# Finer hand-offs at the start of the merge pipeline: the first unit of turned activations and the first two weight pieces pass between ScalarE, VectorE and TensorE in smaller parts

A Trainium2 kernel in raw Bass, reviewed for correctness before it was run.

## The reference

~~~python
import math
import jax, jax.numpy as jnp
from jax import lax
import numpy as np
D_MODEL = 2048
BATCH = 1
SEQ = 512
DEPTH = 1
A_HEADS = 8
A_HEAD_DIM = 64
A_V_DIM = 2 * A_HEAD_DIM
A_WIDTH = A_HEADS * A_V_DIM
B_HEADS = 8
B_Q_LORA = 512
B_KV_LORA = 512
B_NOPE = 128
B_ROPE = 64
B_V_DIM = 128
B_WIDTH = B_HEADS * B_V_DIM
N_BRANCH = 2
ROPE_THETA = 10000.0
NORM_EPS = 1e-6
SUBLN_EPS = 1e-5
Q_BLOCK = 128
A_Q_COLS = A_HEADS * 2 * A_HEAD_DIM
A_K_COLS = A_HEADS * 2 * A_HEAD_DIM
A_V_COLS = A_WIDTH
A_G_COLS = A_WIDTH
B_CQ_COLS = B_Q_LORA
B_CKV_COLS = B_KV_LORA
B_KR_COLS = B_ROPE
B_G_COLS = B_WIDTH
MERGE_COLS = N_BRANCH * D_MODEL
_SIZES = [A_Q_COLS, A_K_COLS, A_V_COLS, A_G_COLS, B_CQ_COLS, B_CKV_COLS, B_KR_COLS, B_G_COLS, MERGE_COLS]
IN_COLS = sum(_SIZES)
SPLIT_POINTS = [int(v) for v in np.cumsum(_SIZES)[:-1]]
kernel_name = "hybrid_diffattn_mla_gated_encoder"
def _rmsnorm(x, g, eps=NORM_EPS):
    xf = x.astype(jnp.float32)
    y = xf * lax.rsqrt(jnp.mean(xf * xf, axis=-1, keepdims=True) + eps)
    return y.astype(x.dtype) * g
def _lambda_init(layer_idx):
    return 0.8 - 0.6 * math.exp(-0.3 * layer_idx)
def _alibi_slopes(n_heads):
    return jnp.asarray([2.0 ** (-8.0 * (h + 1) / n_heads) for h in range(n_heads)], dtype=jnp.float32)
def _rope_cos_sin(pos):
    half = B_ROPE // 2
    inv = ROPE_THETA ** (-jnp.arange(half, dtype=jnp.float32) / half)
    ang = pos.astype(jnp.float32)[..., None] * inv
    return jnp.cos(ang), jnp.sin(ang)
def _apply_rope(t, cos, sin):
    half = t.shape[-1] // 2
    t1 = t[..., :half].astype(jnp.float32)
    t2 = t[..., half:].astype(jnp.float32)
    out = jnp.concatenate([t1 * cos - t2 * sin, t1 * sin + t2 * cos], axis=-1)
    return out.astype(t.dtype)
def _to_blocks(t):
    b, s = t.shape[0], t.shape[1]
    nb = s // Q_BLOCK
    return t.reshape(b, nb, Q_BLOCK, *t.shape[2:]).swapaxes(0, 1)
def _from_blocks(t):
    nb, b = t.shape[0], t.shape[1]
    return t.swapaxes(0, 1).reshape(b, nb * Q_BLOCK, *t.shape[3:])
def _diff_attention(q1, q2, k1, k2, v, pos_f, lam, slopes):
    scale = A_HEAD_DIM ** -0.5
    def one_block(args):
        qb1, qb2, pb = args
        dist = jnp.abs(pb[:, :, None] - pos_f[:, None, :])
        bias = -slopes[None, :, None, None] * dist[:, None]
        s1 = jnp.einsum('bqhd,bkhd->bhqk', qb1, k1).astype(jnp.float32) * scale + bias
        s2 = jnp.einsum('bqhd,bkhd->bhqk', qb2, k2).astype(jnp.float32) * scale + bias
        p = jax.nn.softmax(s1, axis=-1) - lam * jax.nn.softmax(s2, axis=-1)
        return jnp.einsum('bhqk,bkhe->bqhe', p.astype(v.dtype), v)
    out = lax.map(one_block, (_to_blocks(q1), _to_blocks(q2), _to_blocks(pos_f)))
    return _from_blocks(out)
def _mla_attention(q_nope, q_rope, k_nope, k_rope, v):
    scale = (B_NOPE + B_ROPE) ** -0.5
    def one_block(args):
        qn, qr = args
        s = (jnp.einsum('bqhd,bkhd->bhqk', qn, k_nope)
             + jnp.einsum('bqhr,bkr->bhqk', qr, k_rope)).astype(jnp.float32) * scale
        p = jax.nn.softmax(s, axis=-1)
        return jnp.einsum('bhqk,bkhe->bqhe', p.astype(v.dtype), v)
    out = lax.map(one_block, (_to_blocks(q_nope), _to_blocks(q_rope)))
    return _from_blocks(out)
def setup_inputs(seed: int = 0) -> dict:
    key = jax.random.key(seed)
    ks = jax.random.split(key, 20)
    f32 = jnp.float32
    nrm = lambda k, shape, fan_in: jax.random.normal(k, shape, f32) * (fan_in ** -0.5)
    gain = lambda k, shape: 1.0 + 0.02 * jax.random.normal(k, shape, f32)
    x = jax.random.normal(ks[0], (BATCH, SEQ, D_MODEL), f32)
    offsets = jax.random.randint(ks[1], (BATCH, 1), 0, 1024, dtype=jnp.int32)
    positions = (jnp.arange(SEQ, dtype=jnp.int32)[None, :] + offsets).astype(jnp.int32)
    return {
        "x": x,
        "positions": positions,
        "norm_g": gain(ks[2], (DEPTH, D_MODEL)),
        "w_in": nrm(ks[3], (DEPTH, D_MODEL, IN_COLS), D_MODEL),
        "lam_q1": 0.1 * jax.random.normal(ks[4], (DEPTH, A_HEAD_DIM), f32),
        "lam_k1": 0.1 * jax.random.normal(ks[5], (DEPTH, A_HEAD_DIM), f32),
        "lam_q2": 0.1 * jax.random.normal(ks[6], (DEPTH, A_HEAD_DIM), f32),
        "lam_k2": 0.1 * jax.random.normal(ks[7], (DEPTH, A_HEAD_DIM), f32),
        "a_subln_g": gain(ks[8], (DEPTH, A_V_DIM)),
        "w_oa": nrm(ks[9], (DEPTH, A_WIDTH, D_MODEL), A_WIDTH),
        "q_norm_g": gain(ks[10], (DEPTH, B_Q_LORA)),
        "w_uq": nrm(ks[11], (DEPTH, B_Q_LORA, B_HEADS * (B_NOPE + B_ROPE)), B_Q_LORA),
        "kv_norm_g": gain(ks[12], (DEPTH, B_KV_LORA)),
        "w_ukv": nrm(ks[13], (DEPTH, B_KV_LORA, B_HEADS * (B_NOPE + B_V_DIM)), B_KV_LORA),
        "w_ob": nrm(ks[14], (DEPTH, B_WIDTH, D_MODEL), B_WIDTH),
        "w_out": nrm(ks[15], (DEPTH, D_MODEL, D_MODEL), D_MODEL),
        "final_g": gain(ks[16], (D_MODEL,)),
    }
def reference(x, positions, norm_g, w_in, lam_q1, lam_k1, lam_q2, lam_k2, a_subln_g, w_oa,
              q_norm_g, w_uq, kv_norm_g, w_ukv, w_ob, w_out, final_g):
    b, s, _ = x.shape
    pos_f = positions.astype(jnp.float32)
    slopes = _alibi_slopes(A_HEADS)
    cos, sin = _rope_cos_sin(positions)
    for layer in range(DEPTH):
        lam_init = _lambda_init(layer)
        h = _rmsnorm(x, norm_g[layer])
        proj = h @ w_in[layer]
        aq, ak, av, ag, cq, ckv, kr, bg, mg = jnp.split(proj, SPLIT_POINTS, axis=-1)
        aq = aq.reshape(b, s, A_HEADS, 2, A_HEAD_DIM)
        ak = ak.reshape(b, s, A_HEADS, 2, A_HEAD_DIM)
        av = av.reshape(b, s, A_HEADS, A_V_DIM)
        lam = (jnp.exp(jnp.sum(lam_q1[layer].astype(jnp.float32) * lam_k1[layer].astype(jnp.float32)))
               - jnp.exp(jnp.sum(lam_q2[layer].astype(jnp.float32) * lam_k2[layer].astype(jnp.float32)))
               + lam_init)
        oa = _diff_attention(aq[..., 0, :], aq[..., 1, :], ak[..., 0, :], ak[..., 1, :], av,
                             pos_f, lam, slopes)
        oa = _rmsnorm(oa, a_subln_g[layer], SUBLN_EPS) * (1.0 - lam_init)
        ya = (oa.reshape(b, s, A_WIDTH) * jax.nn.silu(ag)) @ w_oa[layer]
        q = (_rmsnorm(cq, q_norm_g[layer]) @ w_uq[layer]).reshape(b, s, B_HEADS, B_NOPE + B_ROPE)
        kv = (_rmsnorm(ckv, kv_norm_g[layer]) @ w_ukv[layer]).reshape(b, s, B_HEADS, B_NOPE + B_V_DIM)
        q_nope, q_rope = q[..., :B_NOPE], q[..., B_NOPE:]
        k_nope, vb = kv[..., :B_NOPE], kv[..., B_NOPE:]
        q_rope = _apply_rope(q_rope, cos[:, :, None, :], sin[:, :, None, :])
        k_rope = _apply_rope(kr, cos, sin)
        ob = _mla_attention(q_nope, q_rope, k_nope, k_rope, vb)
        yb = (ob.reshape(b, s, B_WIDTH) * jax.nn.silu(bg)) @ w_ob[layer]
        ga, gb = jnp.split(mg, 2, axis=-1)
        merged = jax.nn.sigmoid(ga) * ya + jax.nn.sigmoid(gb) * yb
        x = x + merged @ w_out[layer]
    return _rmsnorm(x, final_g)
_drawn_inputs = setup_inputs
def setup_inputs(seed=0):
    import zlib
    import numpy as np
    out = dict(_drawn_inputs(seed))
    spreads = {}
    factors = {'norm_g': 5.261,
     'lam_k1': 6.959,
     'lam_q2': 7.335,
     'lam_k2': 2.81,
     'a_subln_g': 8.0,
     'q_norm_g': 8.0,
     'kv_norm_g': 8.0,
     'final_g': 2.904}
    for name, (base, spread) in spreads.items():
        noise = np.random.default_rng([zlib.crc32(name.encode()), seed]).standard_normal(out[name].shape)
        drawn = base * np.exp(spread * noise) if base else spread * noise
        out[name] = __import__('jax').numpy.asarray(drawn.astype(out[name].dtype))
    for name, factor in factors.items():
        out[name] = (out[name] * factor).astype(out[name].dtype)
    return out
~~~

## The kernel before

This version passed the check below.

Parts that the change does not touch are left out, as marked.

~~~python
import math
from collections import namedtuple
from contextlib import ExitStack
import concourse.bass as bass
from concourse import mybir
F32 = mybir.dt.float32
F32R = mybir.dt.float32r
I32 = mybir.dt.int32
ALU = mybir.AluOpType
ACT = mybir.ActivationFunctionType
AX_X = mybir.AxisListType.X
P = 128
SEQ, D_MODEL = 512, 2048
TOK = SEQ // P
KT = D_MODEL // P
HEADS = 8
A_DIM, B_NOPE, B_ROPE = 64, 128, 64
LORA = 512
LT = LORA // P
AQ, AK, AV, AG = 0, 1024, 2048, 3072
CQ, CKV, KR, BG, MG = 4096, 4608, 5120, 5184, 6208
A_SCALE = A_DIM ** -0.5
B_SCALE = (B_NOPE + B_ROPE) ** -0.5
LAM_INIT = 0.8 - 0.6 * math.exp(-0.3 * 0)
SLOPE0, SLOPE_RATIO = 2.0 ** (-8.0 / HEADS), 2.0 ** (-8.0 / HEADS)
NORM_EPS, SUBLN_EPS = 1e-6, 1e-5
SLOTS = 4
AHEAD = 2
A_STEPS, C_STEPS, B_STEPS = 6, 8, 4
A_READS = 3
A_READ0 = HEADS * A_READS
C0 = HEADS * A_STEPS
KR_STEP, VB_STEP = 2, 4
C_TURN_AT = (4, 4, 5, 5, 8, 9, 10, 11)
C_TURN_BANK = (2, 3, 4, 5, 2, 3, 2, 3)
C_LO_AT = (2, 2, 2, 3, 4, 4, 5, 5)
VB_COPIES = 2 * 4
B_READS = 3
# ... lines 39 to 41 left out
Y_UNITS = [(0, 0), (1, 0), (0, 1), (1, 1), (2, 0), (2, 1), (3, 0), (3, 1)]
U_STEPS = 4
Y_STEPS = U_STEPS * len(Y_UNITS)
Y_END = Y0 + Y_STEPS
TURN_AT = {13: (0, 1), 14: (2, 3), 17: (4, 5), 18: (6, 7), 25: (8, 9), 26: (10, 11)}
TURN_OUT = (12, 13, 14, 15)
GATED_AT = {2: (8, 9), 3: (12,), 4: (10, 11, 13), 5: (14, 15)}
HALF_T, HALF_K = SEQ // 2, KT // 2
M_GROUPS, GROUP = 5, 1024
OUT_G = M_GROUPS
M_RAW, M_HI = 6, 3
OWN_RAW = 4
V_SPLIT = 4
PASSES = [("V0", 0, range(V_SPLIT)), ("V", 0, range(V_SPLIT, HALF_K)), ("V1", 0, range(V_SPLIT))]
PASSES += [(kind, g, range(HALF_K)) for g in range(M_GROUPS) for kind in ("X", "Y")]
L_STEPS = KT // 4
OUT_PASSES = [("C", OUT_G, range(L_STEPS)), ("X", OUT_G, range(HALF_K)), ("Y", OUT_G, range(HALF_K)),
              ("L", OUT_G, range(L_STEPS))]
MID = 512
# ... lines 61 to 67 left out
def merge_steps():
# ... lines 69 to 76 left out
    for st in steps:
        if st.n == n_merge:
            free = [0] * OWN_RAW + [n_merge + L_STEPS] * (M_RAW - OWN_RAW)
        shared = HALF_K + V_SPLIT <= st.n < n_merge - M_RAW or n_merge + L_STEPS <= st.n < len(steps) - L_STEPS
        slots = range(M_RAW if shared else OWN_RAW)
        if st.n == len(steps) - L_STEPS - 1:
            slots = range(OWN_RAW, M_RAW)
        st.raw = min(slots, key=lambda slot: free[slot])
        turn[st.raw] += 1
        st.landed, st.free_at = 32 * turn[st.raw], free[st.raw]
        free[st.raw] = st.n + 1
        if st.n >= n_merge:
            st.hi = (st.n - n_merge) % M_HI
    steps[-1].hi = M_HI
    return steps, n_merge
MERGE, N_MERGE = merge_steps()
OUT0, N_ALL = N_MERGE, len(MERGE)
MID_SPLIT, MID_END = OUT0 + L_STEPS + HALF_K, OUT0 + L_STEPS + 2 * HALF_K
V_STEPS = HALF_K + V_SPLIT
V_HALF = HALF_K - 1
def end_of(kind, g):
    return max(st.n for st in MERGE if st.kind == kind and st.g == g) + 1
FIRST_END = [end_of("X", g) for g in range(M_GROUPS + 1)]
SECOND_END = [end_of("Y", g) for g in range(M_GROUPS + 1)]
SHARED_END = max(st.n for st in MERGE[:N_MERGE] if st.raw >= OWN_RAW) + 1
LATE_AT = (N_MERGE - 3, N_MERGE - 2)
LOW_FIRST = [V_STEPS, V_STEPS + 1] + FIRST_END[:M_GROUPS] + SECOND_END[:M_GROUPS - 1]
LOW_FIRST += [OUT0 + L_STEPS + i for i in (0, 1, 2, 4)] + [MID_SPLIT, MID_SPLIT + 2]
assert SHARED_END < LATE_AT[0]
UNIT_PAIR = [0, 1, 2, 3, 4, 5, 6, 7, 4, 5, 6, 7, 0, 1, 2, 3]
UNIT_BANK = [2, 3, 4, 5, 6, 7, 4, 5, 6, 7, 4, 5, 6, 7, 4, 5]
EARLY_UNITS = 6
TURN_X_AT = {0: (6,), 1: (7,), 2: (8, 9, 10, 11), 3: (12, 13, 14, 15)}
RAW_AT, SUMS_AT, S12_LO_AT, S34_LO_AT = 4, 5, 6, 7
S12_HI_AT, S34_HI_AT, STORE_A21_AT = 5, 6, 4
C_SQUARE_AT, C_SCALE_AT, C_VAR_AT = (8, 9, 12, 13), (11, 12, 15, 16), (10, 14)
TWO_PI_1 = 6.28125
TWO_PI_2 = 1.93500518798828125e-3
TWO_PI_3 = 2 * math.pi - TWO_PI_1 - TWO_PI_2
GATED_ORDER = [head for step in sorted(GATED_AT) for head in GATED_AT[step]]
HALVED = (0, 3)
def his_by(n):
    return n + 1 + sum(s <= n for s in HALVED)
WARM_UP, WARM_UP_TURN = 20, 2
ROUND_1 = 1.5 * 2.0 ** 23
ROUND_2048 = 1.5 * 2.0 ** 34
PI_DOWN = 3.1415925
FINAL_STORES = [(1, "last", slice(3 * SEQ, 4 * SEQ)), (2, "start", slice(0, MID))]
X_PARTS = [(0, slice(0, D_MODEL // 2)), (0, slice(D_MODEL // 2, D_MODEL)), (1, slice(0, D_MODEL // 2)),
           (1, slice(D_MODEL // 2, D_MODEL)), (2, slice(0, D_MODEL)), (3, slice(0, D_MODEL))]
X_SPLIT = 2
X_HOME = [2, 3, 0, 1]
HALF_PIECE = SEQ
class Piece:
    def __init__(self, first, loop=0, stride=0):
        self.first = first
        self.slot = first % SLOTS
        self.n = loop * stride + first
# ... lines 135 to 146 left out
def hybrid_encoder(nc, x, positions, norm_g, w_in, lam_q1, lam_k1, lam_q2, lam_k2, a_subln_g, w_oa,
                   q_norm_g, w_uq, kv_norm_g, w_ukv, w_ob, w_out, final_g, consts, out):
    ctx = ExitStack()
    with ctx:
        KB = 1024
# ... lines 152 to 154 left out
        def sem(name):
            return ctx.enter_context(nc.semaphore(name))
# ... lines 157 to 272 left out
        duo = [ctx.enter_context(nc.psum_tensor(f"duo{i}", [P, 2 * SEQ], F32)) for i in range(4)]
# ... lines 274 to 280 left out
        c_d = nc.dram_tensor("compressed", (SEQ, 2 * LORA), F32, kind="Internal").ap()
        v_d = nc.dram_tensor("values", (SEQ, HEADS * P), F32, kind="Internal").ap()
        a21_d = nc.dram_tensor("h_part", (P, HALF_K * HALF_T), F32, kind="Internal").ap()
        start_d = nc.dram_tensor("start_columns", (SEQ, MID), F32, kind="Internal").ap()
        sig_d = nc.dram_tensor("gates", (SEQ, 2 * D_MODEL), F32, kind="Internal").ap()
        ACC = bank[0:2]
        SC = bank[2:6]
        TR = bank[6]
        OB = bank[7]
# ... lines 290 to 360 left out
        LOW, HIGH = slice(0, 64), slice(64, P)
        BH = HEADS
        def b_banks(pair):
            return (ACC[1], ACC[0]) if pair[1] == LOW else (ACC[0], ACC[1])
        LAST_PAIR = (HEADS // 2 - 1, HIGH)
        def tile_no(head, t):
            return head * TOK + (t + 1)
        def blocks(own, first_shared, second_shared, st, p0, p1):
            if st.raw >= OWN_RAW:
                return (first_shared, second_shared)[st.raw - OWN_RAW][:, 2 * p0:2 * p1, HALF_T:SEQ]
            return own[:, st.raw, p0 * SEQ:p1 * SEQ].rearrange("p (a b) -> p a b", b=HALF_T)
        def raw_of(st, p0, p1):
            if st.n >= OUT0:
                return blocks(o_raw, o_spare, o_spare2, st, p0, p1)
            return blocks(m_raw, spare, h_raw, st, p0, p1)
        def lo_of(st, p0, p1):
            if st.n >= OUT0:
                return blocks(o_lo, mg_hi, mg_lo, st, p0, p1)
            return blocks(m_lo, h_hi, h_lo, st, p0, p1)
        def hi_of(st, p0, p1):
            own = o_hi[st.hi] if st.n >= OUT0 else m_hi[:, st.hi, :]
            return own[:, p0 * SEQ:p1 * SEQ].rearrange("p (a b) -> p a b", b=HALF_T)
        L_BANK = [6, 7, 0, 1]
# ... lines 384 to 391 left out
        def _(sp):
            def load(piece, parts):
# ... lines 394 to 396 left out
                for dst, src in parts:
                    sp.dma_start(dst, src).then_inc(landed[piece.slot], 16)
            def rows(w, r0, n, col, width):
                return w[0, r0 * P:(r0 + n) * P, bass.ds(col, width)].rearrange("(k p) c -> p k c", p=P)
# ... lines 401 to 451 left out
            def merge_piece(n):
# ... lines 453 to 455 left out
                if st.kind in ("C", "L"):
# ... lines 457 to 459 left out
                    for dst, src in parts:
                        sp.dma_start(dst, src).then_inc(m_in[st.raw], 16)
                    return
                w, col = w_in, CQ
# ... lines 464 to 474 left out
                for dst, src in parts:
                    sp.dma_start(dst, src).then_inc(m_in[st.raw], 16)
            def y_piece(i):
                cb, branch = Y_UNITS[i // U_STEPS]
# ... lines 479 to 508 left out
            for i, (t, cols) in enumerate(X_PARTS):
                if i == X_SPLIT + 2:
                    merge_piece(0)
                    with nc.allow_non_contiguous_dma("gains by partition"):
                        sp.dma_start(g_in, norm_g[0, :].rearrange("(t p) -> p t", p=P)).then_inc(g_in_in, 16)
                    merge_piece(1)
                    merge_piece(2)
# ... lines 516 to 583 left out
            for t in range(TOK):
                for n, part_name, cols in FINAL_STORES:
                    sp.wait_ge(scaled_v, t * 2 + n)
                    part_of = {"last": last_x, "start": start}[part_name]
                    sp.dma_start(out[0, t * P:(t + 1) * P, cols], part_of[:, t, :]).then_inc(stored, 16)
            sp.wait_ge(stored, 16 * TOK * (len(FINAL_STORES) + 1))
        @block.gpsimd
        def _(pool):
# ... lines 592 to 624 left out
        def _(act):
            def split_hi(piece, cols=2 * HALF_PIECE):
                act.wait_ge(landed[piece.slot], (piece.turn + 1) * 32)
                act.activation(w_hi[:, piece.slot, 0:cols], w_raw[:, piece.slot, 0:cols], ACT.Copy
                               ).then_inc(hi_ready, 1)
# ... lines 630 to 682 left out
            def c_hi_of(i):
                act.wait_ge(c_turned, i + 1)
                act.activation(c_hi[:, i, :], bank[C_TURN_BANK[i]][:, :], ACT.Copy,
                               scale=(g_kv, g_q)[i // LT][:, i % LT:i % LT + 1]).then_inc(c_hi_ready, 1)
            def rope_tables():
                act.wait_ge(angle_ready, 1)
                act.activation(sin_t[:, :], cos_t[:, :], ACT.Sin).then_inc(trig_ready, 1)
                act.activation(eg[:, :], cos_t[:, :], ACT.Abs).then_inc(a_chain, 1)
                act.wait_ge(a_chain, 1)
                act.activation(cos_t[:, :], eg[:, :], ACT.Sin, scale=-1.0, bias=half_pi).then_inc(trig_ready, 1)
            def square_x(i):
                t, cols = X_PARTS[i]
# ... lines 695 to 700 left out
                act.activation(square_junk[:, cols], x_tok_in[:, X_HOME[t], cols], ACT.Square,
                               accum_out=total[:, t:t + 1]).then_inc(x_ss_ready, 1)
            def merge_hi(n):
                st = MERGE[n]
                if st.kind in ("X", "Y"):
                    act.wait_ge(m_sum, st.sums)
                else:
                    act.wait_ge(m_in[st.raw], st.landed)
                if n == OUT0:
                    act.wait_ge(y_read, TOK * 7)
                elif n == OUT0 + 1:
                    act.wait_ge(used, Y_END - 2)
                elif n == OUT0 + 2:
                    act.wait_ge(used, Y_END)
                elif n == N_ALL - 1:
                    act.wait_ge(m_used, MID_END)
                elif n >= M_HI:
                    act.wait_ge(m_used, n - (M_HI - 1))
                act.activation(hi_of(st, 0, st.parts), raw_of(st, 0, st.parts), ACT.Copy).then_inc(m_hi_ready, 1)
            def half_hi(n, half):
                st = MERGE[n]
                act.wait_ge(m_in[st.raw], st.landed)
                if n >= M_HI:
                    act.wait_ge(m_used, n - (M_HI - 1))
                act.activation(hi_of(st, 2 * half, 2 * half + 2), raw_of(st, 2 * half, 2 * half + 2), ACT.Copy
                               ).then_inc(m_hi_ready, 1)
            def unit_hi(i):
                act.wait_ge(x_turned, i + 1)
                half = slice(0, HALF_T) if i < 8 else slice(HALF_T, SEQ)
                for j in range(2):
                    k = 2 * UNIT_PAIR[i] + j
                    last = act.activation(h_hi[:, k, half], bank[UNIT_BANK[i]][:, j * HALF_T:(j + 1) * HALF_T], ACT.Copy,
                                          scale=g_in[:, k:k + 1])
                last.then_inc(h_hi_ready, 1)
            def late_hi(j, place=h_place):
                if place.turn:
# ... lines 737 to 779 left out
            def scale_c(t):
                act.wait_ge(c_rstd_ready, t // 2 + 1)
                act.wait_ge(c_squared, 2 * t + 2)
                for j in range(2):
                    part = c_rows[t][:, j * SEQ:(j + 1) * SEQ]
                    act.activation(part, part, ACT.Copy, scale=c_rstd[:, 2 * t + j:2 * t + j + 1]).then_inc(c_scaled, 1)
                act.wait_ge(c_scaled, 2 * t + 2)
                act.dma_start(c_d[t * P:(t + 1) * P, :], c_rows[t][:, :]).then_inc(v_out[t // 2], 16)
# ... lines 788 to 801 left out
            def keep_start(t):
# ... lines 803 to 806 left out
                if t >= 2:
                    act.wait_ge(start_out[t % 2], 16)
                act.activation(o_keep[:, t % 2, :], bank[t][:, :], ACT.Copy).then_inc(v_kept, 1)
                act.wait_ge(v_kept, TOK + VB_COPIES + t + 1)
                act.dma_start(start_d[t * P:(t + 1) * P, :], o_keep[:, t % 2, :]).then_inc(start_out[t % 2], 16)
# ... lines 812 to 836 left out
                if g:
                    act.activation(post_u2[:, :], post_u2[:, :], ACT.Sigmoid).then_inc(g21_ready, 1)
                    act.wait_ge(g21_ready, g)
                block_out(post_u2, g, 1, 0, g21_out)
            def gate22(g):
                act.wait_ge(c22_ready, g + 1)
                act.wait_ge(c12_ready, g + 1)
                if g:
                    act.activation(post_x[:, :], post_x[:, :], ACT.Sigmoid).then_inc(g22_ready, 1)
                    act.wait_ge(g22_ready, g)
                block_out(post_x, g, 1, 1, g22_out)
            act.wait_ge(ones_set, 5)
            act.activation(f_sum[:, 0:1], ones, ACT.Square)
            for i in range(4):
                square_x(i)
            half_hi(0, 0)
            act.wait_ge(g_in_in, 16)
            unit_hi(0)
            half_hi(0, 1)
            for i in range(1, 3):
                unit_hi(i)
            merge_hi(1)
            for i in range(3, EARLY_UNITS):
                unit_hi(i)
            merge_hi(2)
            square_x(4)
            unit_hi(6)
            square_x(5)
            unit_hi(7)
            half_hi(3, 0)
            half_hi(3, 1)
            for i in range(8, 12):
                unit_hi(i)
            merge_hi(4)
            for i in range(12, 16):
                unit_hi(i)
            merge_hi(5)
            act.wait_ge(gains_in, 16 * 3)
            def merge_step(n):
                if n + 1 in FIRST_END:
                    keep_p1(MERGE[n].g)
                if n + AHEAD < N_MERGE:
                    merge_hi(n + AHEAD)
                if n + 1 in SECOND_END:
                    keep_p2(MERGE[n].g)
                if n == STORE_A21_AT:
                    store_a21()
# ... lines 884 to 920 left out
            def logarithm(h):
                act.wait_ge(o_summed, h)
                act.activation(vT[:, :], TR[:, :], ACT.Ln, bias=eps_t, scale=1.0 / P).then_inc(o_log_ready, 1)
            def root(h):
                act.wait_ge(o_log_ready, h)
                act.activation(vT[:, :], vT[:, :], ACT.Exp, scale=-0.5).then_inc(o_rstd_ready, 1)
            def a_step(s, head, cur, prev):
                h = head.h
# ... lines 929 to 1021 left out
            def b_step(s, h, pair, cur, prev):
                H = h + BH
# ... lines 1024 to 1118 left out
            def scale_a(t):
                act.wait_ge(f_rstd_ready, t + 1)
                act.activation(mid[:, t, :], mid[:, t, :], ACT.Copy, scale=f_rstd[:, t:t + 1]).then_inc(scaled_a, 1)
                act.wait_ge(scaled_a, t + 1)
                act.dma_start(out[0, t * P:(t + 1) * P, MID:3 * SEQ], mid[:, t, :]).then_inc(stored, 16)
# ... lines 1124 to 1157 left out
        def _(dve):
# ... lines 1159 to 1163 left out
            def split_lo(piece, cols=2 * HALF_PIECE):
                dve.wait_ge(hi_ready, piece.after(0))
                dve.tensor_tensor(w_lo[:, piece.slot, 0:cols], w_raw[:, piece.slot, 0:cols],
                                  w_hi[:, piece.slot, 0:cols].bitcast(F32), ALU.subtract).then_inc(lo_ready, 1)
            def proj_split_lo(dst, src, n):
                dve.wait_ge(proj_hi, n)
                dve.tensor_tensor(dst[:, 1, :], src[:, :], dst[:, 0, :].bitcast(F32), ALU.subtract
                                  ).then_inc(acc_read, 1)
            def pt_lo(head, t, src):
                dve.wait_ge(pt_hi_ready, tile_no(head, t))
                c = slice((t % 2) * P, (t % 2 + 1) * P)
                dve.tensor_tensor(pt[:, 1, :, c], src[:, :].rearrange("p (k c) -> p k c", k=TOK),
                                  pt[:, 0, :, c].bitcast(F32), ALU.subtract).then_inc(pt_lo_ready, 1)
            def max_a(head, t, first):
                n = tile_no(head, t)
# ... lines 1179 to 1193 left out
            def norm_a(head, t):
# ... lines 1195 to 1205 left out
                dve.scalar_tensor_tensor(e[:, t % 2, 0, :], e[:, t % 2, 0, :], rs[:, b:b + 1], e[:, t % 2, 1, :],
                                         ALU.mult, ALU.subtract).then_inc(p_ready, 1)
            def max_b(head, t):
                n = tile_no(head, t)
# ... lines 1210 to 1225 left out
            def v_lo(head, src):
                dve.wait_ge(v_hi_ready, head + 1)
                dve.tensor_tensor(v_hl[:, 1, :, :], src, v_hl[:, 0, :, :].bitcast(F32), ALU.subtract
                                  ).then_inc(v_lo_ready, 1)
            def rope_angles(part):
                r, n1, n0 = cos_t, sin_t, rope_n
                if part == 0:
# ... lines 1233 to 1246 left out
            def norm_tile(t):
# ... lines 1248 to 1261 left out
                else:
                    norm_x(t, slice(0, D_MODEL // 2))
                    norm_x(t, slice(D_MODEL // 2, D_MODEL))
            def part_lo(st, p0, p1, done):
                dve.tensor_tensor(lo_of(st, p0, p1), raw_of(st, p0, p1), hi_of(st, p0, p1).bitcast(F32),
                                  ALU.subtract).then_inc(done, 1)
            def merge_lo(n):
                st = MERGE[n]
                dve.wait_ge(m_hi_ready, his_by(n))
                part_lo(st, 0, st.parts, m_lo_ready)
            firsts = [0]
            def merge_sums(n):
                st = MERGE[n]
                if st.kind not in ("X", "Y"):
                    return
                p = [raw_of(st, i, i + 1) for i in range(4)]
                def first(dst, a, b):
                    firsts[0] += 1
                    dve.tensor_tensor(dst, a, b, ALU.subtract).then_inc(m_first, 1)
                dve.wait_ge(m_in[st.raw], st.landed)
                if st.kind == "X":
                    first(p[1], p[1], p[0])
                    dve.wait_ge(m_first, firsts[0])
                    dve.tensor_tensor(p[2], p[2], p[1], ALU.subtract).then_inc(m_sum, 1)
                else:
                    first(p[1], p[3], p[1])
                    first(p[0], p[0], p[2])
                    dve.wait_ge(m_first, firsts[0])
                    dve.tensor_tensor(p[0], p[0], p[1], ALU.add).then_inc(m_sum, 1)
            def unit_lo(i):
                dve.wait_ge(h_hi_ready, i + 1)
                half = slice(0, HALF_T) if i < 8 else slice(HALF_T, SEQ)
                for j in range(2):
                    k = 2 * UNIT_PAIR[i] + j
                    last = dve.scalar_tensor_tensor(h_lo[:, k, half], bank[UNIT_BANK[i]][:, j * HALF_T:(j + 1) * HALF_T],
                                                    g_in[:, k:k + 1], h_hi[:, k, half].bitcast(F32),
                                                    ALU.mult, ALU.subtract)
                last.then_inc(h_lo_ready, 1)
            def late_lo(j, place=h_place):
                whole = o_spare2 if place.turn else h_raw
                ks = slice(4 * j, 4 * j + 4)
                dve.wait_ge(late_hi_ready, 2 * place.turn + j + 1)
                dve.tensor_tensor(place.lo[:, ks, HALF_T:SEQ], whole[:, ks, HALF_T:SEQ],
                                  place.hi[:, ks, HALF_T:SEQ].bitcast(F32), ALU.subtract).then_inc(late_lo_ready, 1)
            def whole_of(j, place=h_place):
                if place.turn:
                    dve.wait_ge(mg_lo_ready, 12 + 4 * j)
                    dve.wait_ge(merged_ready, 4 * TOK)
                    dve.wait_ge(y_read, 8 * TOK)
                    dve.wait_ge(used, Y_END)
                else:
                    dve.wait_ge(h_lo_ready, len(UNIT_PAIR))
                ks = slice(4 * j, 4 * j + 4)
                low = slice(HALF_K + 4 * j, HALF_K + 4 * j + 4)
                for dst, k, toks in ((place.a21[:, ks, :], ks, slice(HALF_T, SEQ)),
                                     (place.a22[:, ks, :], low, slice(HALF_T, SEQ)),
                                     (place.s34_raw[:, ks, 0, :], ks, slice(0, HALF_T)),
                                     (place.s34_raw[:, ks, 1, :], low, slice(0, HALF_T))):
                    dve.tensor_tensor(dst, place.hi[:, k, toks].bitcast(F32), place.lo[:, k, toks].bitcast(F32), ALU.add
                                      ).then_inc(h_raw_ready, 1)
            def sums_of(j, place=h_place):
                ks = slice(4 * j, 4 * j + 4)
                s1, s2 = place.s12_raw[:, ks, 0, :], place.s12_raw[:, ks, 1, :]
                a11, a12, a21, a22 = place.s34_raw[:, ks, 0, :], place.s34_raw[:, ks, 1, :], place.a21[:, ks, :], place.a22[:, ks, :]
                done = 2 * place.turn + j + 1
                dve.wait_ge(h_raw_ready, 4 * done)
                dve.tensor_tensor(s1, a21, a22, ALU.add).then_inc(s1_ready, 1)
                dve.wait_ge(s1_ready, done)
                dve.tensor_tensor(s2, s1, a11, ALU.subtract).then_inc(s2_ready, 1)
                dve.wait_ge(s2_ready, done)
                dve.tensor_tensor(a12, a12, s2, ALU.subtract).then_inc(s4_ready, 1)
                dve.tensor_tensor(a11, a11, a21, ALU.subtract).then_inc(s3_ready, 1)
            def s12_lo_of(j, place=h_place):
                dve.wait_ge(s12_hi_ready, 2 * place.turn + j + 1)
                dve.wait_ge(s4_ready, 2 * place.turn + j + 1)
                ks = slice(4 * j, 4 * j + 4)
                dve.tensor_tensor(place.s12_lo[:, ks, :, :], place.s12_raw[:, ks, :, :], place.s12_hi[:, ks, :, :].bitcast(F32),
                                  ALU.subtract).then_inc(s12_lo_ready, 1)
            def s34_lo_of(j, place=h_place):
                dve.wait_ge(s34_hi_ready, 2 * place.turn + j + 1)
                ks = slice(4 * j, 4 * j + 4)
                dve.tensor_tensor(place.s34_lo[:, ks, :, :], place.s34_raw[:, ks, :, :], place.s34_hi[:, ks, :, :].bitcast(F32),
                                  ALU.subtract).then_inc(s34_lo_ready, 1)
            def sum_u2(g):
                dve.wait_ge(b_full, 2 * g + 1)
# ... lines 1347 to 1371 left out
            def sum_c21(g):
                dve.wait_ge(m_used, SECOND_END[g])
                dve.wait_ge(c22_ready, g + 1)
                dve.tensor_tensor(post_u2[:, :], post_u2[:, :], duo[3][:, :], ALU.subtract).then_inc(c21_ready, 1)
            def sum_c11(g):
                dve.wait_ge(p2_ready, g + 1)
# ... lines 1378 to 1395 left out
                dve.tensor_tensor(o_u2[:, :, :], ob, o_u2[:, :, :], ALU.add)
                dve.tensor_tensor(o_x[:, :, :], ob, o_w[:, :, :], ALU.add).then_inc(c22_ready, 1)
            def out_c12():
                dve.wait_ge(c_full, OUT_G + 1)
                dve.wait_ge(c22_ready, OUT_G + 1)
                dve.tensor_tensor(o_w[:, :, :], oc, o_w[:, :, :], ALU.add).then_inc(c12_ready, 1)
            def out_c21_c11():
                dve.wait_ge(m_used, MID_END)
                dve.wait_ge(c22_ready, OUT_G + 1)
                dve.tensor_tensor(o_u2[:, :, :], o_u2[:, :, :], od, ALU.subtract).then_inc(c21_ready, 1)
                dve.wait_ge(a_full, 2 * OUT_G + 2)
                dve.tensor_tensor(o_p1[:, :, :], o_p1[:, :, :], oa, ALU.add).then_inc(c11_ready, 1)
            norm_tile(0)
            norm_tile(1)
            dve.wait_ge(g_in_in, 16)
            dve.wait_ge(m_hi_ready, 1)
            part_lo(MERGE[0], 0, 1, m_lo_first)
            unit_lo(0)
            part_lo(MERGE[0], 1, 2, m_lo_first)
            unit_lo(1)
            dve.wait_ge(m_hi_ready, 2)
            part_lo(MERGE[0], 2, 4, m_lo_ready)
            unit_lo(2)
            merge_lo(1)
            for i in range(3, EARLY_UNITS):
                unit_lo(i)
            merge_lo(2)
            norm_tile(2)
            unit_lo(6)
            norm_tile(3)
            unit_lo(7)
            dve.wait_ge(m_hi_ready, his_by(3) - 1)
            part_lo(MERGE[3], 0, 2, m_lo_first)
            dve.wait_ge(m_hi_ready, his_by(3))
            part_lo(MERGE[3], 2, 4, m_lo_ready)
            for i in range(8, 12):
                unit_lo(i)
            merge_lo(4)
            for i in range(12, 16):
                unit_lo(i)
            def merge_step(n):
                ends = n + 1 in SECOND_END
                if n + 1 < N_MERGE and n in LOW_FIRST:
                    merge_lo(n + 1)
                if n + AHEAD < N_MERGE and not ends:
                    merge_sums(n + AHEAD)
                if n + 1 < N_MERGE and n not in LOW_FIRST:
                    merge_lo(n + 1)
                if ends:
                    if n + AHEAD < N_MERGE:
# ... lines 1446 to 1573 left out
            def c_lo_of(i):
# ... lines 1575 to 1578 left out
                dve.scalar_tensor_tensor(c_lo[:, i, :], bank[C_TURN_BANK[i]][:, :], (g_kv, g_q)[i // LT][:, i % LT:i % LT + 1],
                                         c_hi[:, i, :].bitcast(F32), ALU.mult, ALU.subtract).then_inc(c_lo_ready, 1)
            def rotate(i, src, read=None):
                dve.wait_ge(rope_shifted, i + 1)
# ... lines 1583 to 1590 left out
            def kr_split_lo(piece):
                dve.wait_ge(hi_ready, piece.after(0))
                of_tiles = w_hi[:, piece.slot, :].rearrange("p (k c) -> p k c", k=8)[:, :, B_ROPE:2 * B_ROPE]
                raw_tiles = w_raw[:, piece.slot, :].rearrange("p (k c) -> p k c", k=8)[:, :, B_ROPE:2 * B_ROPE]
                dve.tensor_tensor(of_tiles, raw_tiles, of_tiles.bitcast(F32), ALU.subtract).then_inc(lo_ready, 1)
            for s in range(C_STEPS):
                if KR_STEP <= s + AHEAD < VB_STEP:
# ... lines 1598 to 1625 left out
            def b_step(s, h, pair, cur, prev):
                H = h + BH
# ... lines 1628 to 1677 left out
            def quarter_lo(i):
                dve.wait_ge(ga_hi_ready, i + 1)
                heads, toks = slice(4 * (i % 2), 4 * (i % 2) + 4), slice((i // 2) * HALF_T, (i // 2 + 1) * HALF_T)
                dve.tensor_tensor(ga_lo[:, heads, toks], gated[:, :].rearrange("p (h c) -> p h c", h=2 * HEADS)[:, heads, toks],
                                  ga_hi[:, heads, toks].bitcast(F32), ALU.subtract).then_inc(ga_lo_ready, 1)
            for s in range(2):
                split_lo(Piece(B0 + B_STEPS * last + s + AHEAD))
                b_step(s, last, LAST_PAIR, True, True)
            def gated_lo(head):
                dve.wait_ge(g_hi_ready, GATED_ORDER.index(head) + 1)
                dve.tensor_tensor(gb_hl[:, head - HEADS, 1, :], gated[:, head * SEQ:(head + 1) * SEQ],
                                  gb_hl[:, head - HEADS, 0, :].bitcast(F32), ALU.subtract).then_inc(g_lo_ready, 1)
            def gate_y(u, t):
                cb, branch = Y_UNITS[u]
# ... lines 1692 to 1714 left out
            def merged_lo(kt):
                dve.wait_ge(mg_hi_ready, kt + 1)
                dve.tensor_tensor(mg_lo[:, kt, :], turn_bank(kt)[:, :], mg_hi[:, kt, :].bitcast(F32),
                                  ALU.subtract).then_inc(mg_lo_ready, 1)
            for s in range(Y_STEPS):
                if s == 2:
# ... lines 1721 to 1798 left out
            def add_x(t):
                dve.wait_ge(chunk_done, (TOK - 1) + t + 1)
                dve.wait_ge(last_in, 16)
                dve.tensor_tensor(last_x[:, t, :], bank[L_BANK[t]][:, :], last_x[:, t, :], ALU.add).then_inc(x_added, 1)
            def variance(t):
                dve.wait_ge(f_squared, 2 * TOK + t + 1)
# ... lines 1805 to 1817 left out
        def _(pe):
# ... lines 1819 to 1845 left out
            def scores_b(h, t, prev):
                H = h + BH
# ... lines 1848 to 1881 left out
                    last = three(OB[:, pair * 2 * P:(pair + 1) * 2 * P], v_hl[:, 0, k, :], v_hl[:, 1, k, :],
                                 pt[:, 0, k, :], pt[:, 1, k, :], k == 0, k == TOK - 1)
                last.then_inc(pv_done, 1)
            def feature_sums(done):
                pe.matmul(TR[:, :], ones_sq[:, :], vT_hi[:, :], start=True, stop=False)
                pe.matmul(TR[:, :], ones_sq[:, :], vT_lo[:, :], start=False, stop=True).then_inc(done, 1)
            pe.wait_ge(cst_in, 16)
            pe.wait_ge(ones_set, 5)
            def turn_unit(i, t):
                for j in range(2):
                    k = 2 * UNIT_PAIR[i] + j
                    c = j * HALF_T + (t % 2) * P
                    last = pe.transpose(bank[UNIT_BANK[i]][:, c:c + P], x_tok_in[:, X_HOME[t], k * P:(k + 1) * P], ident)
                return last
            def turn_whole(i):
                pe.wait_ge(h_lo_ready, i - 3)
                if i == 8:
                    pe.wait_ge(x_normed, TOK + 1)
                half = 2 * (i >= 8)
                turn_unit(i, half)
                turn_unit(i, half + 1).then_inc(x_turned, 1)
            for _ in range(WARM_UP):
                pe.matmul(bank[0][:, 0:P], ident, ident, start=True, stop=True)
            pe.wait_ge(x_normed, 1)
            for i in range(EARLY_UNITS):
                turn_unit(i, 0)
            for _ in range(WARM_UP_TURN):
                pe.matmul(bank[0][:, 0:P], ident, ident, start=True, stop=True)
            for i in range(EARLY_UNITS):
                pe.wait_ge(x_normed, 2 if i < HALF_K // 2 else 3)
                turn_unit(i, 1).then_inc(x_turned, 1)
            def block_of(place, which, k, j):
                if which in ("S1", "S2", "S3", "S4"):
# ... lines 1915 to 1921 left out
            def product(st, duo_no, which, part_no):
                place = place_of(st.g)
                dst = place.duos["ABCD".index(duo_no)]
                w_high, w_low = hi_of(st, part_no, part_no + 1), lo_of(st, part_no, part_no + 1)
                for j in range(2):
                    hi, lo = block_of(place, which, st.k, j)
                    last = three(dst[:, j * SEQ:(j + 1) * SEQ], hi, lo, w_high, w_low, st.first, st.final)
                return last
            def start_columns(st):
# ... lines 1931 to 1933 left out
                    pe.wait_ge(mg_lo_ready, KT)
                for t in range(TOK):
                    if st.first:
                        pe.wait_ge(y_read, TOK * 6 + t + 1)
                    q = slice(t * P, (t + 1) * P)
                    for j in range(4):
                        kt = 4 * st.k + j
                        last = three(bank[t][:, :], mg_hi[:, kt, q], mg_lo[:, kt, q], hi_of(st, j, j + 1),
                                     lo_of(st, j, j + 1), kt == 0, kt == KT - 1)
                    if st.final and t < TOK - 1:
                        last.then_inc(chunk_done, 1)
                return last
            def values(st, half):
                i = st.k
                if half == 0:
                    pe.wait_ge(h_lo_ready, i + 1)
                    first_k, last_k = 0, KT - 1
                else:
                    if st.n == V_SPLIT:
                        pe.wait_ge(h_lo_ready, len(UNIT_PAIR))
                    first_k, last_k = 2 * V_SPLIT, 2 * V_SPLIT - 1
                for j in range(2):
                    k = 2 * i + j
                    if st.n == 3 and j == 0:
                        pe.wait_ge(m_lo_first, 3)
                    if st.n in HALVED and j:
                        pe.wait_ge(m_lo_ready, st.n + 1)
                    for t in (2 * half, 2 * half + 1):
                        if st.n == 0 and j == 0 and t == 1:
                            pe.wait_ge(h_lo_ready, 2)
                        q = slice(t * P, (t + 1) * P)
                        for c in range(2):
                            if st.n == 0 and j == 0 and t == 0:
                                pe.wait_ge(m_lo_first, c + 1)
                            w_high, w_low = hi_of(st, 2 * j + c, 2 * j + c + 1), lo_of(st, 2 * j + c, 2 * j + c + 1)
                            last = three(bank[2 * t + c][:, :], h_hi[:, k, q], h_lo[:, k, q], w_high, w_low,
                                         k == first_k, k == last_k)
                return last
            def merge_product(n):
                st = MERGE[n]
                g, k = st.g, st.k
                if n not in HALVED:
                    pe.wait_ge(m_lo_ready, n + 1)
                if st.kind == "V0":
                    return values(st, 0)
                if st.kind == "V1":
                    return values(st, 1)
                if st.kind == "V":
                    last = values(st, 0)
                    if st.final:
# ... lines 1984 to 2189 left out
            def b_extras(s, h, pair, cur, prev):
                H = h + BH
# ... lines 2192 to 2298 left out
            for t in range(TOK):
# ... lines 2300 to 2305 left out
                for n in range(MID_END, N_ALL):
                    st = MERGE[n]
                    if t == 0:
                        pe.wait_ge(m_lo_ready, n + 1)
                    for j in range(4):
                        kt = 4 * st.k + j
# ... lines 2312 to 2314 left out
_INS = ['x', 'positions', 'norm_g', 'w_in', 'lam_q1', 'lam_k1', 'lam_q2', 'lam_k2', 'a_subln_g', 'w_oa',
        'q_norm_g', 'w_uq', 'kv_norm_g', 'w_ukv', 'w_ob', 'w_out', 'final_g']
def kernel(**inputs):
# ... lines 2318 to 2329 left out
    for name, a in [(n, inputs[n]) for n in _INS] + [("consts", consts)]:
        a = _np.ascontiguousarray(a)
        arrays[f"in_{name}_dram"] = a
        args.append(nc.dram_tensor(f"in_{name}_dram", a.shape, _mybir.dt.from_np(a.dtype), kind="ExternalInput").ap())
    args.append(nc.dram_tensor("out_0_dram", (1, SEQ, D_MODEL), _mybir.dt.float32, kind="ExternalOutput").ap())
# ... lines 2335 to 2338 left out
~~~

## The change

The change shortens the start-up of the first projection. Weight piece 0 is rounded and split in finer parts, piece 1 is split in halves, and unit 0 of the turned activations goes through ScalarE and VectorE one K-tile at a time. TensorE can then begin its first products as soon as one K-tile and one weight part are ready. The semaphore targets of `m_hi_ready`, `h_hi_ready`, `h_lo_ready` and `m_lo_first` are renumbered to match.

~~~diff
--- before.py
+++ after.py
@@ -113,11 +113,12 @@
 TWO_PI_1 = 6.28125
 TWO_PI_2 = 1.93500518798828125e-3
 TWO_PI_3 = 2 * math.pi - TWO_PI_1 - TWO_PI_2
 GATED_ORDER = [head for step in sorted(GATED_AT) for head in GATED_AT[step]]
-HALVED = (0, 3)
+HALVED = (0, 1, 3)
+SPLIT_HIS = (0, 0, 1, 3)
 def his_by(n):
-    return n + 1 + sum(s <= n for s in HALVED)
+    return n + 1 + sum(s <= n for s in SPLIT_HIS)
 WARM_UP, WARM_UP_TURN = 20, 2
 ROUND_1 = 1.5 * 2.0 ** 23
 ROUND_2048 = 1.5 * 2.0 ** 34
 PI_DOWN = 3.1415925
@@ -716,8 +717,17 @@
                     act.wait_ge(m_used, MID_END)
                 elif n >= M_HI:
                     act.wait_ge(m_used, n - (M_HI - 1))
                 act.activation(hi_of(st, 0, st.parts), raw_of(st, 0, st.parts), ACT.Copy).then_inc(m_hi_ready, 1)
+            def first_hi(part):
+                st = MERGE[0]
+                act.wait_ge(m_in[st.raw], st.landed)
+                act.activation(hi_of(st, part, part + 1), raw_of(st, part, part + 1), ACT.Copy).then_inc(m_hi_ready, 1)
+            def first_unit_hi(j):
+                act.wait_ge(x_turned, 1)
+                k = 2 * UNIT_PAIR[0] + j
+                act.activation(h_hi[:, k, 0:HALF_T], bank[UNIT_BANK[0]][:, j * HALF_T:(j + 1) * HALF_T], ACT.Copy,
+                               scale=g_in[:, k:k + 1]).then_inc(h_hi_ready, 1)
             def half_hi(n, half):
                 st = MERGE[n]
                 act.wait_ge(m_in[st.raw], st.landed)
                 if n >= M_HI:
@@ -848,15 +858,17 @@
             act.wait_ge(ones_set, 5)
             act.activation(f_sum[:, 0:1], ones, ACT.Square)
             for i in range(4):
                 square_x(i)
-            half_hi(0, 0)
             act.wait_ge(g_in_in, 16)
-            unit_hi(0)
+            for j in range(2):
+                first_hi(j)
+                first_unit_hi(j)
+            unit_hi(1)
             half_hi(0, 1)
-            for i in range(1, 3):
-                unit_hi(i)
-            merge_hi(1)
+            unit_hi(2)
+            half_hi(1, 0)
+            half_hi(1, 1)
             for i in range(3, EARLY_UNITS):
                 unit_hi(i)
             merge_hi(2)
             square_x(4)
@@ -1287,10 +1299,16 @@
                     first(p[1], p[3], p[1])
                     first(p[0], p[0], p[2])
                     dve.wait_ge(m_first, firsts[0])
                     dve.tensor_tensor(p[0], p[0], p[1], ALU.add).then_inc(m_sum, 1)
+            def first_unit_lo(j):
+                dve.wait_ge(h_hi_ready, j + 1)
+                k = 2 * UNIT_PAIR[0] + j
+                dve.scalar_tensor_tensor(h_lo[:, k, 0:HALF_T], bank[UNIT_BANK[0]][:, j * HALF_T:(j + 1) * HALF_T],
+                                         g_in[:, k:k + 1], h_hi[:, k, 0:HALF_T].bitcast(F32), ALU.mult, ALU.subtract
+                                         ).then_inc(h_lo_ready, 1)
             def unit_lo(i):
-                dve.wait_ge(h_hi_ready, i + 1)
+                dve.wait_ge(h_hi_ready, i + 2)
                 half = slice(0, HALF_T) if i < 8 else slice(HALF_T, SEQ)
                 for j in range(2):
                     k = 2 * UNIT_PAIR[i] + j
                     last = dve.scalar_tensor_tensor(h_lo[:, k, half], bank[UNIT_BANK[i]][:, j * HALF_T:(j + 1) * HALF_T],
@@ -1309,9 +1327,9 @@
                     dve.wait_ge(merged_ready, 4 * TOK)
                     dve.wait_ge(y_read, 8 * TOK)
                     dve.wait_ge(used, Y_END)
                 else:
-                    dve.wait_ge(h_lo_ready, len(UNIT_PAIR))
+                    dve.wait_ge(h_lo_ready, len(UNIT_PAIR) + 1)
                 ks = slice(4 * j, 4 * j + 4)
                 low = slice(HALF_K + 4 * j, HALF_K + 4 * j + 4)
                 for dst, k, toks in ((place.a21[:, ks, :], ks, slice(HALF_T, SEQ)),
                                      (place.a22[:, ks, :], low, slice(HALF_T, SEQ)),
@@ -1407,17 +1425,21 @@
                 dve.tensor_tensor(o_p1[:, :, :], o_p1[:, :, :], oa, ALU.add).then_inc(c11_ready, 1)
             norm_tile(0)
             norm_tile(1)
             dve.wait_ge(g_in_in, 16)
-            dve.wait_ge(m_hi_ready, 1)
-            part_lo(MERGE[0], 0, 1, m_lo_first)
-            unit_lo(0)
-            part_lo(MERGE[0], 1, 2, m_lo_first)
+            for j in range(2):
+                dve.wait_ge(m_hi_ready, j + 1)
+                part_lo(MERGE[0], j, j + 1, m_lo_first)
+                first_unit_lo(j)
             unit_lo(1)
-            dve.wait_ge(m_hi_ready, 2)
-            part_lo(MERGE[0], 2, 4, m_lo_ready)
+            dve.wait_ge(m_hi_ready, his_by(0))
+            part_lo(MERGE[0], 2, 3, m_lo_first)
+            part_lo(MERGE[0], 3, 4, m_lo_ready)
             unit_lo(2)
-            merge_lo(1)
+            dve.wait_ge(m_hi_ready, his_by(1) - 1)
+            part_lo(MERGE[1], 0, 2, m_lo_first)
+            dve.wait_ge(m_hi_ready, his_by(1))
+            part_lo(MERGE[1], 2, 4, m_lo_ready)
             for i in range(3, EARLY_UNITS):
                 unit_lo(i)
             merge_lo(2)
             norm_tile(2)
@@ -1893,9 +1915,9 @@
                     c = j * HALF_T + (t % 2) * P
                     last = pe.transpose(bank[UNIT_BANK[i]][:, c:c + P], x_tok_in[:, X_HOME[t], k * P:(k + 1) * P], ident)
                 return last
             def turn_whole(i):
-                pe.wait_ge(h_lo_ready, i - 3)
+                pe.wait_ge(h_lo_ready, i - 2)
                 if i == 8:
                     pe.wait_ge(x_normed, TOK + 1)
                 half = 2 * (i >= 8)
                 turn_unit(i, half)
@@ -1945,27 +1967,36 @@
                 return last
             def values(st, half):
                 i = st.k
                 if half == 0:
-                    pe.wait_ge(h_lo_ready, i + 1)
+                    if st.n == 0:
+                        pe.wait_ge(h_lo_ready, 1)
+                    else:
+                        pe.wait_ge(h_lo_ready, i + 2)
                     first_k, last_k = 0, KT - 1
                 else:
                     if st.n == V_SPLIT:
-                        pe.wait_ge(h_lo_ready, len(UNIT_PAIR))
+                        pe.wait_ge(h_lo_ready, len(UNIT_PAIR) + 1)
                     first_k, last_k = 2 * V_SPLIT, 2 * V_SPLIT - 1
                 for j in range(2):
                     k = 2 * i + j
+                    if st.n == 1 and j == 0:
+                        pe.wait_ge(m_lo_first, 4)
                     if st.n == 3 and j == 0:
-                        pe.wait_ge(m_lo_first, 3)
-                    if st.n in HALVED and j:
+                        pe.wait_ge(m_lo_first, 5)
+                    if st.n in (1, 3) and j:
                         pe.wait_ge(m_lo_ready, st.n + 1)
                     for t in (2 * half, 2 * half + 1):
-                        if st.n == 0 and j == 0 and t == 1:
-                            pe.wait_ge(h_lo_ready, 2)
                         q = slice(t * P, (t + 1) * P)
                         for c in range(2):
                             if st.n == 0 and j == 0 and t == 0:
                                 pe.wait_ge(m_lo_first, c + 1)
+                            if st.n == 0 and j == 0 and t == 1:
+                                pe.wait_ge(h_lo_ready, c + 2)
+                            if st.n == 0 and j == 1 and t == 0 and c == 0:
+                                pe.wait_ge(m_lo_first, 3)
+                            if st.n == 0 and j == 1 and t == 0 and c == 1:
+                                pe.wait_ge(m_lo_ready, 1)
                             w_high, w_low = hi_of(st, 2 * j + c, 2 * j + c + 1), lo_of(st, 2 * j + c, 2 * j + c + 1)
                             last = three(bank[2 * t + c][:, :], h_hi[:, k, q], h_lo[:, k, q], w_high, w_low,
                                          k == first_k, k == last_k)
                 return last
~~~

## The check

The check is the build for the chip, then a run in the instruction-level simulator with its race detector on. The run must end, and the outputs must be finite and agree with the reference within bounds. The ways it can end:

A. it passes
B. a data race: two accesses to the same memory (SBUF, PSUM or DRAM) that nothing orders, a PSUM bank conflict among them
C. a semaphore race: a wait that different increments can meet, or an increment or clear that is not ordered with a wait and can change what the wait sees
D. deadlock or hang: instructions wait on each other for ever, whether the build finds the cycle, the simulator stops, or the run times out
E. NaN or inf turns up in an output or on the way
F. wrong values: finite, but they differ from the reference by more than the check allows
G. a read of memory that was never written or still holds another tile's data, or an access out of bounds
H. the build refuses the kernel: no space, an operand or instruction that the hardware rules do not allow, or a check of the builder such as low-precision accumulation
I. the chip stops the program with an error

## The review, before the run

**`m_hi_ready` (ScalarE increments, VectorE waits).** The new order is `first_hi(0)`=1, `first_hi(1)`=2, `half_hi(0, 1)`=3, `half_hi(1, 0)`=4, `half_hi(1, 1)`=5, `merge_hi(2)`=6, piece 3 = 7 and 8, `merge_hi(4)`=9. With `SPLIT_HIS = (0, 0, 1, 3)`, `his_by` gives 3, 5, 6, 8, 9 for n = 0 to 4. The `his_by(1) - 1` and `his_by(3) - 1` waits are 4 and 7. All match, and later pieces keep the constant offset.

**`h_hi_ready` and `h_lo_ready`.** Unit 0 now counts two and unit i ends at i + 2. `unit_lo` waits for `i + 2`. The `values` wait is 1 for step 0 and `i + 2` after that. Both full waits become `len(UNIT_PAIR) + 1` = 17.

In `turn_whole`, `i - 2` must cover the last reader of the reused bank.
- Unit 6 takes bank 4 from unit 2, which ends at 4.
- Unit 8 takes bank 6 from unit 4, which ends at 6.
- Unit 10 takes bank 4 from unit 6, which ends at 8.
- Unit 14 takes bank 4 from unit 10, which ends at 12.

All are exact.

**`m_lo_first` and `m_lo_ready`.** VectorE raises `m_lo_first` to 1, 2, 3 for piece 0, 4 for piece 1 and 5 for piece 3. TensorE waits for `c + 1`, 3, 4 and 5. `m_lo_ready` still rises once per piece, after the last part, so its meaning of "piece finished" survives. Step 1 joins `HALVED`, so `merge_product` skips its wait. `values` supplies `m_lo_first` 4 for j = 0 and `m_lo_ready` 2 for j = 1.

**Step 0 on TensorE.** K-tile 0 needs `h_lo_ready` 1. Token tile 1 writes banks 2 and 3, which held units 0 and 1. `pe.wait_ge(h_lo_ready, c + 2)` gives 2 for bank 2 (both halves of unit 0 read) and 3 for bank 3 (unit 1 read). K-tile 1 is covered by the same waits. ScalarE's reads are ordered through VectorE's `h_hi_ready` waits.

**Progress.** `g_in_in` moves earlier on ScalarE, and the sync engine issues that load right after `merge_piece(0)`. `half_hi(3, …)` still waits for `m_used` 1, which step 0 supplies. ScalarE and VectorE visit units and pieces in compatible orders. No cycle was found.

**Slots, shapes, numerics.** Parts are 512 columns wide and unit halves are 256. Every K-tile, scale column and bank half matches the old `unit_hi`/`unit_lo`. `m_hi` and `m_lo` parts are disjoint, and accumulation flags are unchanged. Each engine raises its own counters in order, so no wait can be met by another engine's increment.

**Least trusted place.** Unit 0 lies in bank 2, K-tile 0 in columns 0–255 and K-tile 1 in columns 256–511. Previously ScalarE finished both reads before VectorE began.

Now `first_unit_lo(0)` waits only for `h_hi_ready` 1, while ScalarE goes on to `first_unit_hi(1)` without waiting for VectorE. Both engines may read bank 2 at once. By rough cost, VectorE reads from about 650 to 1040 ns after the first `m_hi_ready`, and ScalarE's second read starts near 970 ns.

The Trainium skill's page on PSUM says that ScalarE and VectorE reads of one bank and quadrant collide on silicon, even at disjoint columns. The bytes are disjoint and neither access writes, so an ordinary data-race rule has nothing to report. A bank rule that counts reads against reads would report it. A one-line wait would remove the hazard on hardware.

**Left open.** Omitted code could hold a literal count of `h_lo_ready` or `m_hi_ready`. Every shown use was renumbered, including both full-count waits, which argues against it.

Chances: A 56%, B 34%, C 1%, D 3%, E 1%, F 2%, G 1%, H 1%, I 1%.

Forecast: A

## The result

The version failed with a data race.

~~~text
PsumBankConflict: PSUM bank conflict (core 0): DVE READ(duo1) and the earlier Activation READ(duo1) both use PSUM bank 2, partitions 0-31, and nothing orders them: the earlier instruction is Activation instruction #9 and engine DVE is only synchronized with Activation instructions through #7. Two engines may not access one 2048-byte PSUM bank within the same 32-partition quadrant at the same time, reads included and whether or not their bytes overlap (here partitions 0-127 on Activation and 0-127 on DVE): the bank is one single-ported RAM per partition and the hardware does not arbitrate. On trn2 the NEFF runs to completion and NRT reports TRAINIUM_NC_ERROR_TYPE_PSUM_COLLISION (NRT_EXEC_COMPLETED_WITH_ERR, code 1004), a colliding read can return corrupted data and a colliding Activation or DVE write is mostly dropped; measured for every pairing of a PE write, an Activation read or write and a DVE read or write in one block, clean across quadrants and across banks. Order the two with a semaphore wait, or put them on different banks. (neuron-cc's scheduler fences such pairs, in a pass concourse does not run; Tile serializes the accesses to each PSUM bank.)
Prior Instruction I-1242 : ACT Activation wait:S[x_turned]>=1 out=[dt.float32r@h_hi_49_set+512:[[8192, 128], [1, 256]]] in=[dt.float32@duo1_set+256:[[1024, 128], [1, 256]], 0, dt.float32@small_141_set+1:[[160, 128], [1, 1]], 0] func=ActivationFunctionType.Copy  update:S[h_hi_ready]++1
Current Instruction I-2771 : DVE TensorScalarPtr wait:S[h_hi_ready]>=1 out=[dt.float32r@h_lo_50_set:[[8192, 128], [1, 256]]] in=[dt.float32@duo1_set:[[1024, 128], [1, 256]], dt.float32@small_141_set:[[160, 128], [1, 1]], dt.float32@h_hi_49_set:[[8192, 128], [1, 256]]] op0=AluOpType.mult reverse0=False op1=AluOpType.subtract reverse1=False apply_transpose=False is_tensor_scalar_addr=False is_scalar_tensor_tensor=True is_tensor_tensor_scan=False negate_second_output=False  update:S[h_lo_ready]++1
~~~

## The repair

A later version passed the same check. Against the failing version:

~~~diff
--- before.py
+++ after.py
@@ -854,21 +854,22 @@
                 if g:
                     act.activation(post_x[:, :], post_x[:, :], ACT.Sigmoid).then_inc(g22_ready, 1)
                     act.wait_ge(g22_ready, g)
                 block_out(post_x, g, 1, 1, g22_out)
             act.wait_ge(ones_set, 5)
             act.activation(f_sum[:, 0:1], ones, ACT.Square)
             for i in range(4):
                 square_x(i)
             act.wait_ge(g_in_in, 16)
-            for j in range(2):
-                first_hi(j)
-                first_unit_hi(j)
+            first_hi(0)
+            first_unit_hi(0)
+            first_unit_hi(1)
+            first_hi(1)
             unit_hi(1)
             half_hi(0, 1)
             unit_hi(2)
             half_hi(1, 0)
             half_hi(1, 1)
             for i in range(3, EARLY_UNITS):
                 unit_hi(i)
             merge_hi(2)
             square_x(4)
@@ -1295,19 +1296,19 @@
                     first(p[1], p[1], p[0])
                     dve.wait_ge(m_first, firsts[0])
                     dve.tensor_tensor(p[2], p[2], p[1], ALU.subtract).then_inc(m_sum, 1)
                 else:
                     first(p[1], p[3], p[1])
                     first(p[0], p[0], p[2])
                     dve.wait_ge(m_first, firsts[0])
                     dve.tensor_tensor(p[0], p[0], p[1], ALU.add).then_inc(m_sum, 1)
             def first_unit_lo(j):
-                dve.wait_ge(h_hi_ready, j + 1)
+                dve.wait_ge(h_hi_ready, 2)
                 k = 2 * UNIT_PAIR[0] + j
                 dve.scalar_tensor_tensor(h_lo[:, k, 0:HALF_T], bank[UNIT_BANK[0]][:, j * HALF_T:(j + 1) * HALF_T],
                                          g_in[:, k:k + 1], h_hi[:, k, 0:HALF_T].bitcast(F32), ALU.mult, ALU.subtract
                                          ).then_inc(h_lo_ready, 1)
             def unit_lo(i):
                 dve.wait_ge(h_hi_ready, i + 2)
                 half = slice(0, HALF_T) if i < 8 else slice(HALF_T, SEQ)
                 for j in range(2):
                     k = 2 * UNIT_PAIR[i] + j
~~~

## Which parts matter

Each of these was run through the same check:

- only the part of the repair at lines 863 to 865 (from `for j in range(2):`) of the failing version: failed with a data race, as before
- only the part of the repair at lines 1304 to 1304 (from `dve.wait_ge(h_hi_ready, j + 1)`) of the failing version: passed the check

## Why

**The fault.** Unit 0 of the turned activations lies in PSUM bank 2, since `UNIT_BANK` starts with 2. Its two K-tiles are the two 256-column halves of that bank. ScalarE reads each half in `first_unit_hi(j)`, and VectorE reads each half in `first_unit_lo(j)`.

Before the change, `unit_hi` read both halves and raised `h_hi_ready` only through `last.then_inc(h_hi_ready, 1)`. `unit_lo(0)` waited for that one increment, so both ScalarE reads were over before VectorE read the bank.

The change raises `h_hi_ready` after each half. VectorE then waits with `dve.wait_ge(h_hi_ready, j + 1)`, which is 1 for j = 0. That orders `first_unit_lo(0)` after `first_unit_hi(0)` only. Nothing orders it against `first_unit_hi(1)`, which reads the other half of the same bank.

**How the message arises.** Counting only ScalarE's activations from one gives this order:
- #1 is the `f_sum` square.
- #2 to #5 are `square_x(0)` to `square_x(3)`.
- #6 is `first_hi(0)`.
- #7 is `first_unit_hi(0)`, which sets `h_hi_ready` to 1.
- #8 is `first_hi(1)`.
- #9 is `first_unit_hi(1)`, which sets `h_hi_ready` to 2.

This agrees with "Activation instruction #9" and "only synchronized with Activation instructions through #7".

The operands agree as well. The activation reads `duo1_set+256` and writes `h_hi_49_set+512`, which is j = 1. The VectorE instruction reads `duo1_set` with no offset under `wait:S[h_hi_ready]>=1`, which is j = 0. The bytes are disjoint, but the check's rule covers the whole bank and counts reads against reads.

The j = 1 trip is safe. `first_unit_lo(1)` waits for 2, and ScalarE's next PSUM read is unit 1 in bank 3. No later unit uses bank 2.

**The repair.** The line that removes the fault is `dve.wait_ge(h_hi_ready, 2)` in `first_unit_lo`. Run alone, it passed the check. It makes VectorE's first read of bank 2 wait until both ScalarE reads have completed. That is a real semaphore order and restores what the older code had, so it is a cure and not a silenced check.

The new ScalarE order, with `first_unit_hi(1)` ahead of `first_hi(1)`, does not remove the fault. Run alone, it failed with a data race as before. VectorE still went on at 1, and the second read merely moved closer behind the first. With the wait in place, the new order lets the count of 2 arrive one activation sooner, which bears on time and not on correctness.

The other edits stand in the passing version unchanged: `SPLIT_HIS`, the `i + 2` waits, the `len(UNIT_PAIR) + 1` waits, `turn_whole` and the `m_lo_first` targets. They have nothing to do with this failure.

**What is not settled.** The message gives no times, so it does not show whether the two reads overlapped in the simulated run. How much of the intended speed-up remains after the wait is not shown either. Making ScalarE wait for `h_lo_ready` 1 before `first_unit_hi(1)` would also order the pair; that was not run.

## On a chip

Yes, whenever the two reads overlap: the tool message and the Trainium skill's page on PSUM say that a ScalarE read and a VectorE read of one bank and quadrant collide even at disjoint columns, that the run ends with status 1004, and that colliding reads can return wrong data, here into `h_hi` or `h_lo`. How often they would overlap depends on timing; no chip run is shown.

## The review in hindsight

The review found the exact pair, the bank and the missing order under "Least trusted place", and even that a one-line wait would help. It named the cause but chose another letter: A at 56%, B at 34%.

The sentence "The bytes are disjoint and neither access writes, so an ordinary data-race rule has nothing to report" is true of an ordinary rule, and the next one allows for a bank rule. The step that went wrong is the weighing: the forecast favoured a detector that works by bytes for PSUM, although outcome B in the list of the check names "a PSUM bank conflict among them". The review itself had cited the bank rule, reads against reads included, and spoke of "the hazard on hardware". Having found an unordered pair under that rule, it had no line of code that closed the suspicion.

The code before the change pointed the same way. `unit_hi` raised `h_hi_ready` only on its last read, and `unit_lo` waited for that increment, so the two engines never read one unit's bank at the same time. The change removed exactly that order for unit 0.

The timing estimate could not help the pass either. It had the reads overlapping from about 970 to 1040 ns, and a check of ordering does not depend on the margin.

The counter arithmetic in the rest of the review holds: with that one wait changed, the renumbered semaphores passed.

## What to carry to other kernels

When one hand-off is split into finer ones, check what the old single increment ordered besides the bytes it announced. If both halves lie in one PSUM bank, check that each access of one engine to that bank is ordered, in one direction or the other, against each access of the other engine to the same bank and quadrant. Disjoint columns and read-only access do not excuse an unordered ScalarE and VectorE pair there. After moving a producer's instructions, check again which of them the consumer's wait covers: here the new ScalarE order alone still failed, and the stronger wait alone passed.
